# A change to a kernel

A Trainium2 kernel in Tile. Each change is traced through the code before it is run; then its result is given, and at the end why.

## The reference

~~~python
import jax, jax.numpy as jnp
from jax import lax
import numpy as np
D_MODEL = 2048
BATCH = 1
SEQ = 512
DEPTH = 1
CHUNK = 64
PLE_DIM = 256
EPS = 1e-6
ATT_HEAD_DIM = 64
ATT_WIDTH = D_MODEL // 2
ATT_HEADS = ATT_WIDTH // ATT_HEAD_DIM
BAND_CHUNKS = 9
MAX_REL_DIST = 256
GLA_HEADS = 4
GLA_WIDTH = D_MODEL // 2
GLA_DV = GLA_WIDTH // GLA_HEADS
GLA_KEY_WIDTH = GLA_WIDTH // 2
GLA_DK = GLA_KEY_WIDTH // GLA_HEADS
GLA_GATE_RANK = 16
GLA_GATE_TAU = 16.0
MIX_WIDTH = ATT_WIDTH + GLA_WIDTH
IN_SPLITS = (ATT_WIDTH, ATT_WIDTH, ATT_WIDTH,
             GLA_KEY_WIDTH, GLA_KEY_WIDTH,
             GLA_WIDTH, GLA_WIDTH,
             GLA_GATE_RANK)
IN_PROJ_WIDTH = sum(IN_SPLITS)
D_FF = 5632
CONV_WIDTH = 3
kernel_name = "hybrid_chunked_attn_gla_convffn_ple"
def rms_norm(x, w):
    xf = x.astype(jnp.float32)
    y = xf * lax.rsqrt(jnp.mean(xf * xf, axis=-1, keepdims=True) + EPS)
    return (y * w.astype(jnp.float32)).astype(x.dtype)
def split_cols(t, sizes):
    idx = [int(v) for v in np.cumsum(sizes)[:-1]]
    return jnp.split(t, idx, axis=-1)
def rel_pos_bias(table):
    q_idx = jnp.arange(CHUNK) + (BAND_CHUNKS - 1) * CHUNK
    k_idx = jnp.arange(BAND_CHUNKS * CHUNK)
    dist = jnp.clip(q_idx[:, None] - k_idx[None, :], -MAX_REL_DIST, MAX_REL_DIST) + MAX_REL_DIST
    return table[:, dist]
def chunked_band_attention(q, k, v, bias_table):
    B, T, H, hd = q.shape
    nc = T // CHUNK
    pad = (BAND_CHUNKS - 1) * CHUNK
    band = BAND_CHUNKS * CHUNK
    k_pad = jnp.pad(k, ((0, 0), (pad, 0), (0, 0), (0, 0)))
    v_pad = jnp.pad(v, ((0, 0), (pad, 0), (0, 0), (0, 0)))
    bias = rel_pos_bias(bias_table).astype(jnp.float32)[None]
    key_off = jnp.arange(band) - pad
    q_chunks = q.reshape(B, nc, CHUNK, H, hd).transpose(1, 0, 2, 3, 4)
    scale = hd ** -0.5
    neg = jnp.finfo(jnp.float32).min
    def one_chunk(args):
        c, qc = args
        start = c * CHUNK
        kb = lax.dynamic_slice_in_dim(k_pad, start, band, axis=1)
        vb = lax.dynamic_slice_in_dim(v_pad, start, band, axis=1)
        s = jnp.einsum('bqhd,bkhd->bhqk', qc, kb).astype(jnp.float32) * scale + bias
        valid = (start + key_off) >= 0
        s = jnp.where(valid[None, None, None, :], s, neg)
        pr = jax.nn.softmax(s, axis=-1).astype(vb.dtype)
        return jnp.einsum('bhqk,bkhd->bqhd', pr, vb)
    out = lax.map(one_chunk, (jnp.arange(nc), q_chunks))
    return out.transpose(1, 0, 2, 3, 4).reshape(B, T, H * hd)
def gated_linear_attention(q, k, v, log_a):
    B, T, H, dk = q.shape
    dv = v.shape[-1]
    nc = T // CHUNK
    def to_chunks(t):
        return t.reshape(B, nc, CHUNK, H, t.shape[-1]).transpose(0, 1, 3, 2, 4).astype(jnp.float32)
    qc = to_chunks(q) * (dk ** -0.5)
    kc = to_chunks(k)
    vc = to_chunks(v)
    b = jnp.cumsum(to_chunks(log_a), axis=3)
    b_last = b[:, :, :, -1:, :]
    q_dec = qc * jnp.exp(b)
    k_inv = kc * jnp.exp(-b)
    k_to_end = kc * jnp.exp(b_last - b)
    causal = jnp.tril(jnp.ones((CHUNK, CHUNK), dtype=bool))
    attn = jnp.where(causal, jnp.einsum('bnhid,bnhjd->bnhij', q_dec, k_inv), 0.0)
    o_intra = jnp.einsum('bnhij,bnhjv->bnhiv', attn, vc)
    chunk_update = jnp.einsum('bnhjd,bnhjv->bnhdv', k_to_end, vc)
    chunk_decay = jnp.exp(b_last[:, :, :, 0, :])
    def step(S, xs):
        upd, dec = xs
        return dec[..., None] * S + upd, S
    S0 = jnp.zeros((B, H, dk, dv), jnp.float32)
    _, S_prev = lax.scan(step, S0, (chunk_update.transpose(1, 0, 2, 3, 4),
                                    chunk_decay.transpose(1, 0, 2, 3)))
    S_prev = S_prev.transpose(1, 0, 2, 3, 4)
    o_inter = jnp.einsum('bnhid,bnhdv->bnhiv', q_dec, S_prev)
    o = o_intra + o_inter
    return o.transpose(0, 1, 3, 2, 4).reshape(B, T, H, dv)
def causal_depthwise_conv(u, w, bias):
    T = u.shape[1]
    up = jnp.pad(u, ((0, 0), (CONV_WIDTH - 1, 0), (0, 0)))
    y = bias
    for tap in range(CONV_WIDTH):
        y = y + up[:, tap:tap + T] * w[tap]
    return y
def setup_inputs(seed: int = 0) -> dict:
    key = jax.random.key(seed)
    ks = jax.random.split(key, 20)
    f32 = jnp.float32
    def nrm(k, shape, scale):
        return jax.random.normal(k, shape, f32) * scale
    def gain(k, shape):
        return 1.0 + 0.05 * jax.random.normal(k, shape, f32)
    return {
        "x": nrm(ks[0], (BATCH, SEQ, D_MODEL), 1.0),
        "p": nrm(ks[1], (DEPTH, BATCH, SEQ, PLE_DIM), 1.0),
        "norm_mix_w": gain(ks[2], (DEPTH, D_MODEL)),
        "w_in": nrm(ks[3], (DEPTH, D_MODEL, IN_PROJ_WIDTH), D_MODEL ** -0.5),
        "att_rel_bias": nrm(ks[4], (DEPTH, ATT_HEADS, 2 * MAX_REL_DIST + 1), 0.3),
        "w_gla_gate_up": nrm(ks[5], (DEPTH, GLA_GATE_RANK, GLA_KEY_WIDTH), GLA_GATE_RANK ** -0.5),
        "b_gla_gate": nrm(ks[6], (DEPTH, GLA_KEY_WIDTH), 0.5),
        "gla_norm_w": gain(ks[7], (DEPTH, GLA_DV)),
        "w_out": nrm(ks[8], (DEPTH, MIX_WIDTH, D_MODEL), MIX_WIDTH ** -0.5),
        "norm_ffn_w": gain(ks[9], (DEPTH, D_MODEL)),
        "w_ffn_up": nrm(ks[10], (DEPTH, D_MODEL, 2 * D_FF), D_MODEL ** -0.5),
        "w_ffn_conv": nrm(ks[11], (DEPTH, CONV_WIDTH, 2 * D_FF), CONV_WIDTH ** -0.5),
        "b_ffn_conv": nrm(ks[12], (DEPTH, 2 * D_FF), 0.02),
        "w_ffn_down": nrm(ks[13], (DEPTH, D_FF, D_MODEL), D_FF ** -0.5),
        "norm_ple_w": gain(ks[14], (DEPTH, D_MODEL)),
        "w_ple_gate": nrm(ks[15], (DEPTH, D_MODEL, D_MODEL), D_MODEL ** -0.5),
        "w_ple_proj": nrm(ks[16], (DEPTH, PLE_DIM, D_MODEL), PLE_DIM ** -0.5),
        "final_norm_w": gain(ks[17], (D_MODEL,)),
    }
def reference(x, p, norm_mix_w, w_in, att_rel_bias, w_gla_gate_up, b_gla_gate, gla_norm_w,
              w_out, norm_ffn_w, w_ffn_up, w_ffn_conv, b_ffn_conv, w_ffn_down,
              norm_ple_w, w_ple_gate, w_ple_proj, final_norm_w):
    B, T, _ = x.shape
    for i in range(DEPTH):
        h = rms_norm(x, norm_mix_w[i])
        proj = h @ w_in[i]
        q_a, k_a, v_a, q_g, k_g, v_g, r_g, gate_lr = split_cols(proj, IN_SPLITS)
        hs_a = (B, T, ATT_HEADS, ATT_HEAD_DIM)
        y_a = chunked_band_attention(q_a.reshape(hs_a), k_a.reshape(hs_a), v_a.reshape(hs_a),
                                     att_rel_bias[i])
        gate_logit = (gate_lr @ w_gla_gate_up[i] + b_gla_gate[i]).astype(jnp.float32)
        log_a = (jax.nn.log_sigmoid(gate_logit) / GLA_GATE_TAU).reshape(B, T, GLA_HEADS, GLA_DK)
        o_g = gated_linear_attention(q_g.reshape(B, T, GLA_HEADS, GLA_DK),
                                     k_g.reshape(B, T, GLA_HEADS, GLA_DK),
                                     v_g.reshape(B, T, GLA_HEADS, GLA_DV), log_a)
        o_g = rms_norm(o_g.astype(x.dtype), gla_norm_w[i]).reshape(B, T, GLA_WIDTH)
        y_g = o_g * jax.nn.silu(r_g)
        x = x + jnp.concatenate([y_a, y_g], axis=-1) @ w_out[i]
        h = rms_norm(x, norm_ffn_w[i])
        u = causal_depthwise_conv(h @ w_ffn_up[i], w_ffn_conv[i], b_ffn_conv[i])
        u_gate, u_val = jnp.split(u, 2, axis=-1)
        x = x + (jax.nn.gelu(u_gate) * u_val) @ w_ffn_down[i]
        h = rms_norm(x, norm_ple_w[i])
        g = jax.nn.sigmoid(h @ w_ple_gate[i])
        x = x + g * (p[i] @ w_ple_proj[i])
    return rms_norm(x, final_norm_w)
_drawn_inputs = setup_inputs
def setup_inputs(seed=0):
    import zlib
    import numpy as np
    out = dict(_drawn_inputs(seed))
    spreads = {}
    factors = {'gla_norm_w': 2.707, 'b_ffn_conv': 4.21, 'norm_ple_w': 21.289, 'att_rel_bias': 3.219}
    for name, (base, spread) in spreads.items():
        noise = np.random.default_rng([zlib.crc32(name.encode()), seed]).standard_normal(out[name].shape)
        drawn = base * np.exp(spread * noise) if base else spread * noise
        out[name] = __import__('jax').numpy.asarray(drawn.astype(out[name].dtype))
    for name, factor in factors.items():
        out[name] = (out[name] * factor).astype(out[name].dtype)
    return out
~~~

## The kernel

This version passes the check below. Parts that the changes do not touch are left out, as marked.

~~~python
from contextlib import ExitStack
import concourse.bass as bass
import concourse.tile as tile
from concourse import mybir
from concourse.masks import make_identity
from concourse._compat import with_exitstack
F32 = mybir.dt.float32
F32R = mybir.dt.float32r
I32 = mybir.dt.int32
AF = mybir.ActivationFunctionType
ALU = mybir.AluOpType
P = 128
T = 512
D = 2048
# ... lines 15 to 17 left out
TT = T // P
# ... lines 19 to 31 left out
SHIFT = {"v": 32, "pp": 48}
SPLIT = (P, 2096)
# ... lines 34 to 38 left out
def encoder_block(ctx: ExitStack, tc: tile.TileContext, A, out):
# ... lines 40 to 43 left out
    pg = ctx.enter_context(tc.tile_pool(name="pages", bufs=1))
# ... lines 45 to 81 left out
    def page(ring, name, dt=F32, shape=(P, 1024)):
        tags = rings[ring]
        i = counts.get(ring, 0)
        counts[ring] = i + 1
        tag = tags[i % len(tags)]
        return page_pool(tag).tile(list(shape), dt, tag=tag, name=name)
    late = []
    def page_pool(tag):
        return late[0] if tag in LATE else pg
# ... lines 91 to 109 left out
    def split(dst, src):
        nc.scalar.activation(dst[:, 0, :], src, AF.Copy)
        nc.vector.tensor_tensor(dst[:, 1, :], src, dst[:, 0, :].bitcast(F32), ALU.subtract)
# ... lines 113 to 156 left out
    pairs = [pg.tile([P, 2, T], F32, tag=t, name=f"pair_{t}") for t in PAIR_TAGS]
    def filler(pool, n, name, **kw):
        nc.gpsimd.memset(pool.tile([P, n], F32, tag=name, name=name, **kw), 0.0)
    for i in range(3):
        if i:
            filler(pg, 16, f"fill{i}")
        pg.tile(list(SPLIT), F32R, tag=f"w{i}", name="wfirst")
        pg.tile([P, 1024], F32, tag=f"r{i}", name="rfirst")
# ... lines 165 to 169 left out
    def place(kt, half):
        t = first[kt // 4] if half and kt < 8 else front.x["R11" if kt < 8 else "R22" if half else "R21", kt % 8 // 4]
        return t[:, :, kt % 4 * 256:kt % 4 * 256 + 256]
    def load_input(kt):
        if kt == 0:
            nc.sync.dma_start(cols, A["cols"])
        xt = xslot(kt, f"x0_{kt}")
        nc.sync.dma_start(xt, A["x"][kt])
# ... lines 178 to 180 left out
    def vproj(src, c, evict, begins=False, between=None):
        ps = [psum_mm(f"v{c}_{t}") for t in range(TT)]
        for kp in range(KD // 2):
            xs = []
            if begins and kp > 0:
                xs.append(load_input(2 * kp))
            hi, lo = wtile(src[c, kp], f"wv{c}_{kp}", 2 if begins and kp < 2 else 1,
                           (lambda: xs.append(load_input(0))) if begins and kp == 0 else None)
            if begins:
                xs.append(load_input(2 * kp + 1))
# ... lines 191 to 194 left out
            if between is not None:
                between(kp)
            for j in range(2):
# ... lines 198 to 200 left out
                for t in range(TT):
                    x = place(kt, t // 2)
                    sl = slice(t % 2 * P, t % 2 * P + P)
                    nc.tensor.matmul(ps[t], x[:, 0, sl], wh, start=kt == 0, stop=False)
                    nc.tensor.matmul(ps[t], x[:, 0, sl], wl, start=False, stop=False)
                    nc.tensor.matmul(ps[t], x[:, 1, sl], wh, start=False, stop=kt == KD - 1)
        for t in range(TT):
            evict(t, ps[t])
    def first_stats():
        rstd_tok([acc], D, rtok)
# ... lines 211 to 220 left out
    def store_pair(xd, k, a, b, t=None):
        t = (page("x", "tp") if t is None else t).rearrange("p (o t) -> p o t", o=4)
        a0, a1, b0, b1 = a[:, 0:256], a[:, 256:512], b[:, 0:256], b[:, 256:512]
        ops = dict(R11=a0, R21=b0, R22=b1, N1=t[:, 0, :], T3=t[:, 1, :], N2=t[:, 2, :], T4=t[:, 3, :])
        def store(*names):
            for op in names if xd else ():
                store_operand(xd, op, k, ops[op])
        store("R11", "R21", "R22")
        vec.tensor_tensor(ops["N1"], a0, a1, ALU.subtract)
        store("N1")
        vec.tensor_tensor(ops["T3"], b1, a1, ALU.subtract)
        store("T3")
        vec.scalar_tensor_tensor(ops["N2"], ops["N1"], -1.0, b1, ALU.mult, ALU.subtract)
        store("N2")
        vec.scalar_tensor_tensor(ops["T4"], ops["N2"], -1.0, b0, ALU.mult, ALU.subtract)
        store("T4")
        return ops
    X_TAGS = [(op, g) for op in ("R11", "R21", "N2", "N1", "T3", "R22", "T4") for g in range(2)]
    def xtile(op, g, name, dt=F32R):
        pool = xa[0] if X_TAGS.index((op, g)) < 6 else xb[0]
        return pool.tile([P, 2, 1024], dt, tag=f"{op}{g}", name=name)
    mixd = operand_scratch("mix", 8)
# ... lines 243 to 248 left out
    class Stage:
        def __init__(self, name, units, kb, xd, weights, after, sums, edge, last=PLAIN, begin=None, begin_at=0,
                     chained=False, pace=None, late=(), single=False, groups=None):
            self.name, self.kb, self.xd, self.weights, self.after = name, kb, xd, weights, after
            self.begin, self.begin_at, self.pace, self.late = begin, begin_at, pace, late
            self.chained, self.tail, self.quarter = chained, [None, None], None
            self.n = (4, kb - 4 - 2 * chained)
            self.x = {}
            n = len(units)
            self.units = [Unit(self, u, last if i >= n - 2 else PLAIN, edge if i < 2 or i >= n - 2 else sums)
                          for i, u in enumerate(units)]
            for i in range(n):
                self.units[i].pos = i
            if single:
                self.groups = [[self.units[i] for i in g] for g in groups or [(i,) for i in range(n)]]
                return
            self.units[0].first = True
            for i in range(2):
                self.units[i].head = i
                self.units[n - 2 + i].last = i
            self.groups = [self.units[:2]] + [[u] for u in self.units[2:-2]] + [self.units[-2:]]
        def load(self, op, g):
            w = self.n[g] * 256
            t = xtile(op, g, f"{self.name}_{op}{g}")
            self.x[op, g] = t
            nc.sync.dma_start(t[:, 1, :w].bitcast(F32), self.xd[op, g][:, :w])
        def split(self, op, g, body=True, tails=(0, 1)):
            w = self.n[g] * 256
            t = self.x[op, g]
            raw = t[:, 1, :w]
            if body:
                act.activation(t[:, 0, :w], raw.bitcast(F32), AF.Copy)
                vec.tensor_tensor(raw, raw.bitcast(F32), t[:, 0, :w].bitcast(F32), ALU.subtract)
            if self.chained and g == 1:
                for i in tails:
                    c, src = slice(512 + 256 * i, 768 + 256 * i), self.tail[i][op]
                    act.activation(t[:, 0, c], src, AF.Copy)
                    vec.tensor_tensor(t[:, 1, c], src, t[:, 0, c].bitcast(F32), ALU.subtract)
    NEEDS = {"own": ("L11", "L12", "S1", "S3", "L22"), "dma": ("L11", "L12", "S1", "S2*", "S3", "L22"), "dve": ("L11", "L12", "L21", "L22", "S1*", "S2*"),
             "s3": ("L11", "L12", "L21", "L22", "S1*", "S2*")}
    class Unit:
        def __init__(self, stage, u, order, sums):
            self.stage, self.u, self.order, self.sums = stage, u, order, sums
            self.first, self.head, self.last = False, None, None
            self.w, self.tag = {}, {}
            self.kind, self.lead = None, self
            if sums in ("own", "dma"):
                self.uses = dict(L11=2, L12=2, S1=2, S2=2, S3=1, L22=1)
                self.made = {"S2", "S4"}
            else:
                self.uses = dict(L11=3, L12=2, S1=2, S2=2, L21=2, L22=2)
# ... lines 300 to 302 left out
            self.left = dict(A=4, B=1, C=2)
# ... lines 304 to 306 left out
    def retire(tag):
        if tag in free:
            free.remove(tag)
        else:
            retired.append(tag)
    def release(tag):
        if tag in retired:
            retired.remove(tag)
        else:
            free.append(tag)
            issue()
    def raw_page(unit, name):
        unit.tag[name] = free.pop(0)
        t = page_pool(unit.tag[name]).tile([P, 1024], F32, tag=unit.tag[name], name=name.lower())
        unit.w[name] = t
        return t
    def made_page(unit, name):
        wanted.remove((unit, name + "*"))
        return raw_page(unit, name)
    def issue():
        kept, i = 0, 0
        while i < len(wanted):
            unit, name = wanted[i]
            if len(free) <= kept:
                return
            if name[-1] == "*":
                kept += 1
# ... lines 334 to 336 left out
            n = unit.stage.kb * P
            t = raw_page(unit, name)[:, :n]
            src = lambda q: unit.stage.weights(unit.u, q)
            if name[0] == "L":
                nc.sync.dma_start(t, src(name))
            else:
                nc.sync.dma_start(t, src("L21"))
                nc.gpsimd.dma_start(t, src("L22" if name == "S1" else "L11"), accum_op=ALU.add)
    def used(unit, name):
        unit.uses[name] -= 1
        if unit.uses[name] == 0:
            release(unit.tag[name])
    def make(unit, name):
# ... lines 350 to 352 left out
        n = unit.stage.kb * P
        w = lambda q: unit.w[q][:, :n]
        if name == "S1":
            vec.tensor_tensor(made_page(unit, "S1")[:, :n], w("L21"), w("L22"), ALU.add)
            used(unit, "L21")
            used(unit, "L22")
            if unit.sums == "s3":
                unit.made.discard("S3")
                nc.gpsimd.dma_start(w("L21"), w("L11"), accum_op=ALU.add)
                used(unit, "L11")
        elif name == "S2":
            make(unit, "S1")
            if unit.sums == "own":
                unit.w["S2"], unit.tag["S2"] = unit.w["L11"], unit.tag["L11"]
                vec.tensor_tensor(w("L11"), w("L11"), w("S1"), ALU.add)
            else:
                vec.tensor_tensor(made_page(unit, "S2")[:, :n], w("S1"), w("L11"), ALU.add)
                used(unit, "L11")
            used(unit, "S1")
        elif name == "S3":
            make(unit, "S1")
            if "S3" in unit.made or unit.sums == "dve":
                vec.tensor_tensor(w("L21"), w("L21"), w("L11"), ALU.add)
                used(unit, "L11")
# ... lines 377 to 379 left out
    def prep(i, own=None):
        prep_low(prep_high(i, own))
    def prep_high(i, own=None):
        if i >= len(steps):
            return None
        unit, prod = steps[i]
        name = PRODUCTS[prod][0]
        n = unit.stage.kb * P
        make(unit, name)
        if prod == unit.order[0] and unit.sums not in ("own", "dma"):
            make(unit, "S1")
        if i + 1 < len(steps):
            nxt, p = steps[i + 1]
            q = PRODUCTS[p][0]
            if (nxt is unit or nxt.paired) and (q != "S4" or "P6" in nxt.w):
# ... lines 395 to 397 left out
        key = {"S4": "S2"}.get(name, "L21" if name == "S3" and unit.sums not in ("own", "dma") else name)
        raw = unit.w[key]
        if own:
            hi, lo = own
        else:
            both = page("w", "wsplit", F32R, SPLIT)
            at = SHIFT.get(unit.kind, 3)
            hi, lo = both[:, at:at + 1024], both[:, at + 1024:at + 2048]
        act.activation(hi[:, :n], raw[:, :n], AF.Copy)
        unit.w[prod] = hi, lo
# ... lines 408 to 417 left out
    def product(unit, prod, at=None, between=None):
# ... lines 419 to 425 left out
        if unit.kind == "v":
            return value_product(unit, op, unit.banks[b][1], hi, lo, fresh)
        t = unit.banks[b][1][:, 0:256]
        st = unit.stage
        kb = st.kb
        kw = {} if fresh else {"skip_group_check": True}
        for p in range(3):
            for k in range(kb):
                if p * kb + k == at:
                    between()
                x = st.x[op, k // 4][:, p % 2, k % 4 * 256:k % 4 * 256 + 256]
                w = (hi, hi, lo)[p][:, k * P:k * P + P]
                ten.matmul(t, w, x, start=fresh and p == k == 0, stop=p == 2 and k == kb - 1, **kw)
    def value_product(unit, op, t, hi, lo, fresh):
        for j in range(2):
            begin = fresh and j == 0
            kw = {} if begin else {"skip_group_check": True}
            for p in range(3):
                for k in range(4):
                    x = unit.stage.x[op, unit.half][:, p % 2, k * 256 + j * P:k * 256 + j * P + P]
                    w = (hi, hi, lo)[p][:, k * 256:k * 256 + 256]
                    ten.matmul(t[:, j * 256:j * 256 + 256], x, w, start=begin and p == k == 0, stop=p == 2 and k == 3, **kw)
    def value_collect(unit, prod):
# ... lines 449 to 453 left out
        if unit.lead.left[b] == 0:
            banks.append(tag)
        quarter, sign = QUARTERS[prod]
        s, h = int(quarter[1]) - 1, int(quarter[2]) - 1
        if h not in unit.pages:
            unit.pages[h] = page("x" if h else "u", "vo").rearrange("p (j f) -> p j f", j=2)
# ... lines 460 to 469 left out
    def collect(unit, prod):
        if prod == "PP":
            return
        if unit.kind == "v":
# ... lines 474 to 478 left out
        if unit.left[b] == 0:
            banks.append(tag)
        if unit.o is None:
            unit.o = page("u", "u").rearrange("p (s t) -> p s t", s=2)
# ... lines 483 to 491 left out
        if unit.last is not None and unit.stage.quarter and unit.parts[quarter] == 0:
            unit.stage.quarter(unit, quarter)
    x_in = A["x"].rearrange("(s m) p t -> m p s t", s=2)
# ... lines 495 to 498 left out
    def load_x(src, unit):
        unit.xs = page("c", "xs").rearrange("p (s t) -> p s t", s=2)
# ... lines 501 to 504 left out
    def squares(unit, at, c=slice(0, T)):
# ... lines 506 to 514 left out
        return [(at + i, k, lambda f=f, s=s: f(s)) for i, k, f, s in ((0, 2, square, 0), (1, 1, add, 0), (1, 2, square, 1),
# ... lines 516 to 521 left out
    def last_quarter(nxt, col):
        def quarter(unit, name):
# ... lines 524 to 526 left out
            if name == "C11":
                t = page("x", "tp").rearrange("p (o t) -> p o t", o=4)
                nxt().tail[unit.last] = dict(R11=a0, R21=b0, R22=b1, N1=t[:, 0, :], T3=t[:, 1, :], N2=t[:, 2, :], T4=t[:, 3, :])
# ... lines 530 to 534 left out
            def parts():
                if name == "C12":
                    vec.tensor_tensor(t["N1"], a0, a1, ALU.subtract)
                    vec.scalar_tensor_tensor(t["N2"], t["N1"], -1.0, b1, ALU.mult, ALU.subtract)
                    vec.tensor_tensor(t["T3"], b1, a1, ALU.subtract)
                if name == "C21":
                    vec.scalar_tensor_tensor(t["T4"], t["N2"], -1.0, b0, ALU.mult, ALU.subtract)
            agenda[now[0] + 1] += [(1, add), (2, scale)]
            agenda[now[0] + 2].append((1, parts))
        return quarter
    def after_norm(dst, xd, col):
        def after(unit):
            if unit.last is not None:
                return [(1, 0, lambda: nc.sync.dma_start(dst[unit.u], unit.xs))] + squares(unit, 6 + unit.last * 2)
            return [(0, 1, lambda: residual(dst, unit)), (1, 2, lambda: weighted(col, unit)),
                    (2, 1, lambda: store_pair(xd, unit.u, unit.o[:, 0, :], unit.o[:, 1, :]))] + squares(unit, 3)
        return after
    def after_add(dst):
        return lambda unit: [({0: 2, 1: 8}.get(unit.head, 0), 1, lambda: residual(dst, unit))]
    rb2 = rb[:, None, :].broadcast_to([P, 2, T])
    held = {}
    def after_up(unit):
        f = unit.u
        def scale():
            vec.tensor_tensor(unit.o, unit.o, rb2, ALU.mult)
            unit.c = page("c", "cv").rearrange("p (s t) -> p s t", s=2)
# ... lines 561 to 571 left out
        def join():
            ci, k, second = unit.slot
            if second:
                store_pair(gd[ci], k, held[0], unit.c[:, 1, :])
            else:
                held[0] = unit.c[:, 1, :]
        if unit.pos - len(unit.stage.units) in unit.stage.late:
# ... lines 579 to 584 left out
    def load_gate(unit):
        load_x(streams[3], unit)
        unit.pp = page("x", "ppl").rearrange("p (s t) -> p s t", s=2)
        nc.sync.dma_start(unit.pp, ppd[unit.u].rearrange("s p t -> p s t"))
    def after_gate(unit):
        o, xs = unit.o, unit.xs
        return [(0, 1, lambda: vec.tensor_tensor(o, o, rb2, ALU.mult)),
                (0, 2, lambda: act.activation(o, o, AF.Sigmoid)),
                (1, 1, lambda: vec.tensor_tensor(o, o, unit.pp, ALU.mult)),
# ... lines 594 to 596 left out
    stages = [Stage("wo", list(range(8)), 8, mixd, blk2(A["w_out"]), after_norm(streams[1], h2d, nffn), "s3", "dma",
                    begin=lambda u: load_x(streams[0], u), begin_at=6, chained=True)]
    order, f0, slots = [], 0, {}
    for ci, n in enumerate(CHUNKS):
        for k in range(n // 2):
            for second in range(2):
                f = f0 + k + second * n // 2
                order.append(f)
                slots[f] = (ci, k, second)
        f0 += n
    stages.append(Stage("up", order, 8, h2d, lambda f, q: A["w_up"][f + FB * (q[1] == "2"), int(q[2]) - 1], after_up,
                        "own", "own", chained=True, pace=(22, 5.8), late={-3: 2, -2: 6, -1: 12}))
    stages[0].quarter = last_quarter(lambda: stages[4], nffn)
    for u in stages[1].units:
        u.slot = slots[u.u]
    vad, ond = scratch("vad", (8, P, TT, P)), scratch("ond", (4, P, 2, T))
    vgd = scratch("vgd", (4, P, TT, 256))
    ps_ = []
    def product3(po, hi, lo, x, first, last):
        ten.matmul(po, hi, x[:, 0, :], start=first, stop=False)
        ten.matmul(po, hi, x[:, 1, :], start=False, stop=False)
        ten.matmul(po, lo, x[:, 0, :], start=False, stop=last)
    def embedding(unit):
# ... lines 620 to 627 stand in the diff
                product3(pp, hi[:, w], lo[:, w], ps_[0][:, k], k == 0, k == 1)
            act.activation(o[:, i % 2, :], pp, AF.Copy)
# ... lines 630 to 635 stand in the diff
    def attend(unit):
        b, M = unit.u, {}
        o = unit.o
        def tile_(name, cols, dt=F32, tag=None, bufs=1):
            return att[0].tile([P, cols], dt, tag=tag or name, name=name, bufs=bufs)
        def load_e():
            if not bias:
                bias.append(pg.tile([P, 2, T], F32, tag="r7", name="bias"))
            for s in range(2):
                nc.sync.dma_start(bias[0][:, s, :], A["bias"][2 * b + s])
# ... lines 646 to 676 left out
        def soft(h):
            t, at = tile_("sc", 1024, bufs=2), 0
            for s in range(2):
                for i, qt in enumerate(TILES[h]):
                    n = P * (qt + 1)
                    sc = M["sc", s, qt] = t[:, at:at + n]
                    mx = M["mx", s, qt] = tile_("mx", 4, bufs=8)
                    at += n
# ... lines 685 to 710 left out
                    for s in range(2):
                        o = (2 * i + kt) * P
                        ten.matmul(M["y"][s * 64:(s + 1) * 64, qt * P:(qt + 1) * P], M["V"][:, kt, s * 64:(s + 1) * 64],
                                   M["PT"][:, s, o:o + P], start=kt == 0, stop=kt == qt)
        def result():
            if b % 2 == 0:
                ypair[:] = [page("c", "yp").rearrange("p (s t) -> p s t", s=2)]
# ... lines 718 to 724 stand in the diff
        return items
# ... lines 726 to 743 stand in the diff
    def gla_constants():
        gla["minus"] = gt("minus", "minus", TT)
        vec.tensor_scalar(gla["minus"], rtok, -1.0, None, ALU.mult)
        gla["reset"] = reset = gt("reset", "reset")
        nc.gpsimd.memset(reset, 1.0)
        nc.gpsimd.memset(reset.rearrange("p (c j) -> p c j", j=CHUNK)[:, :, 0:1], 0.0)
        gla["causal"] = causal = gla["pool"].tile([P, P], I32, name="causal")
        nc.gpsimd.memset(causal, 1)
        nc.gpsimd.affine_select(causal, causal, pattern=[[1, P]], compare_op=ALU.is_ge, fill=0, base=0, channel_multiplier=-1)
        gla["at"] = gt("attnT", "attnT")
        nc.gpsimd.memset(gla["at"], 0.0)
        gla["up"] = gt("up2", "up2")[0:32]
        nc.sync.dma_start(gla["up"], A["gate_up"])
    by_chunk = lambda x: x.rearrange("p (c j) -> p c j", j=CHUNK)
    each = lambda x: x.rearrange("p (c j) -> p c j", j=1).broadcast_to([P, NCH, CHUNK])
    def gla_head(unit):
        hd, M = unit.u - 16, {}
# ... lines 761 to 776 left out
        def sums():
# ... lines 778 to 798 left out
        def gates_begin():
            i = base[unit]
            for t, k, f in ((0, 0, load_v), (0, 6, logits), (1, 2, softplus), (1, 3, least), (2, 2, logs), (3, 1, sums),
                            (4, 1, powers), (4, 3, falls), (6, 1, decays)):
                agenda[i + t].append((k, f))
# ... lines 804 to 832 left out
        def masked():
            vec.copy_predicated(gla["at"].rearrange("p (t j) -> p t j", j=P),
# ... lines 835 to 847 left out
        def outputs(vb):
            po = M["po", vb] = psum_aux("po")
            for t in range(TT):
                sl = slice(t * P, (t + 1) * P)
                ten.matmul(po[:, sl], M["V"][:, t, vb * P:vb * P + P], gla["at"][:, sl], start=True, stop=t == 0)
                if t > 0:
                    ten.matmul(po[:, sl], M["S"][t][:, vb * P:(vb + 1) * P], M["eb2"][:, sl], start=False, stop=True)
        def evict(vb):
            if vb == 0:
                M["o"] = pg.tile([P, 1024], F32, tag="r7", name="og").rearrange("p (v t) -> p v t", v=2)
# ... lines 858 to 880 left out
        unit.early = gates_begin
# ... lines 882 to 893 left out
    def front_after(unit):
        u = unit.u
        return (attend if u < 8 else after_gates if u < 12 else unit.follow if u < 20 else after_value)(unit)
    def front_weights(u, q):
        s, k = q[1] == "2", int(q[2]) - 1
        if u >= 20:
            return A["w_v_a"][(u - 20) // 2, int(s), k, u % 2]
        if u >= 16:
# ... lines 902 to 910 stand in the diff
            u.kind, u.half, u.c = "v", u.u % 2, (u.u - 20) // 2
            u.pages = {}
# ... lines 913 to 920 stand in the diff
        stages.append(Stage(f"dn{ci}", list(range(8)), n // 2, gd[ci], blk2(A[f"w_dn{ci}"]),
                            after_add(mids[ci + 1]) if ci < 2 else after_norm(streams[3], h3d, nple),
                            "dve", "own", begin=lambda u, s=mids[ci]: load_x(s, u), begin_at=0 if ci else 8, late={}))
    stages.append(Stage("pg", list(range(8)), 8, h3d, blk2(A["w_ple_gate"]), after_gate, "own", "own", last=HALVES,
                        begin=load_gate, begin_at=9, chained=True, pace=(15, 5.3), late={}))
    stages[4].quarter = last_quarter(lambda: stages[8], nple)
# ... lines 927 to 942 stand in the diff
    for a, b in zip(stages[3:], stages[4:]):
        i0 = base[a.units[-1]]
        for n, p in enumerate(PLAIN):
            op = PRODUCTS[p][1]
            for g in range(2):
                start = 2 * n + 2 + g
                if g and b.chained:
                    start = max(start, 5)
# ... lines 951 to 958 stand in the diff
                items = gla_head(u)
# ... lines 960 to 974 stand in the diff
        return raw
    def embedding_split(raw, t):
        ps_[:] = [t.rearrange("p h (k t) -> p k h t", k=2)]
# ... lines 978 to 984 stand in the diff
        late.append(ctx.enter_context(tc.tile_pool(name="late", bufs=1, side="right", reuse_waits="tile")))
        use_rings(BACK_RINGS)
        banks.append("b3")
        free.extend(("r6", "r7", "r8"))
        issue()
        nc.sync.dma_start(cw, A["conv"])
    def more_banks():
# ... lines 992 to 998 stand in the diff
                if st.begin:
                    wait = st.begin_at + 9 * n * (st.name == "dn0") if u.head is not None else 2 * n * (u.last is not None)
                    if st.pace and len(group) == 1:
                        wait = int(st.pace[0] + st.pace[1] * u.pos) - 5 - base[u] + base[st.units[0]]
                    if st.name == "dn0" and u.pos == 2:
                        wait = 5
                    agenda[base[u] + n + wait].append((0, lambda u=u: u.stage.begin(u)))
# ... lines 1006 to 1009 left out
    def reload(i):
        t = xtile(("R11", "R21")[i // 2], i % 2, "x3", F32)
# ... lines 1012 to 1021 left out
    def spare(name):
# ... lines 1023 to 1029 left out
    def add_gated(unit, s, c):
        o, xs = unit.o[:, s, c], unit.xs[:, s, c]
        vec.tensor_tensor(o, o, unit.pp[:, s, c], ALU.mult)
        vec.tensor_tensor(xs, xs, o, ALU.add)
        if unit not in sq_page:
            sq_page[unit] = spare("q").rearrange("p (s t) -> p s t", s=2)
        act.activation(sq_page[unit][:, s, c], xs, AF.Square)
    end = len(steps) - 14
    for n in range(2):
        agenda[end + 2].append((0, lambda n=n: reload(n)))
    agenda[end + 7].append((0, lambda: reload(2)))
    for m in range(4):
        agenda[end + 5 + m].append((2, lambda m=m: weigh(m)))
# ... lines 1043 to 1048 left out
    def rstd_begin(ms):
        n = ms.shape[1]
        w = tp.tile([P, 4 * TT], F32, tag="tok", name="tok", bufs=2)
        vec.tensor_scalar(w[:, 0:n], ms, 1.0 / D, EPS, ALU.mult, ALU.add)
# ... lines 1053 to 1063 left out
    def norm_step(i):
        if i == 11:
            norm["ms"] = mean_square(slice(0, T))
        elif i == 12:
# ... lines 1068 to 1071 left out
        elif i == 13:
            norm["pb"] = psum_aux("pb")
            ten.matmul(norm["pb"], ones, norm["dg"], start=True, stop=True)
        elif i == 14:
# ... lines 1076 to 1079 left out
    xa.append(ctx.enter_context(tc.tile_pool(name="xa", bufs=1, side="right")))
    xb.append(ctx.enter_context(tc.tile_pool(name="xb", bufs=1)))
    for op, g in X_TAGS:
        front.x[op, g] = xtile(op, g, f"in_{op}{g}")
    def operand_sums(k):
        pair = pairs[k]
        for s in range(2):
            nc.scalar.activation(pair[:, s, :], pair[:, s, :], AF.Copy, scale=nmix[:, k + 8 * s:k + 8 * s + 1])
        a0, a1, b0, b1 = (pair[:, i // 2, 256 * (i % 2):256 * (i % 2) + 256] for i in range(4))
# ... lines 1089 to 1093 left out
        for op, src in (("N2", b1), ("N1", a0), ("T3", a1), ("T4", b0)):
            split(front.x[op, k // 4][:, :, k % 4 * 256:k % 4 * 256 + 256], src)
# ... lines 1096 to 1100 left out
    with tc.tile_pool(name="first", bufs=1, side="right") as fp:
        first = [fp.tile([P, 2, 1024], F32R, name=f"first{g}") for g in range(2)]
        for c in range(2):
            def evict(t, ps, c=c):
                v = fp.tile([P, T], F32, tag=f"v{t}", name="vo")
                nc.scalar.activation(v, ps, AF.Copy, scale=rtok[:, t:t + 1])
                nc.sync.dma_start(vgd[2 * c:2 * c + 2, :, t].rearrange("b p v -> p b v"), v.rearrange("p (b v) -> p b v", b=2))
            vproj(A["w_v_g"], c, evict, c == 0, operand_step if c else None)
        gl = page("wr", "wgate_r")
        nc.sync.dma_start(gl[:, :256], A["w_gate"])
        glh = page("w", "glh", F32R, SPLIT)
# ... lines 1112 to 1129 left out
    issue()
    prep(0)
    prep(1)
    pctx.close()
    pp_ = ctx.enter_context(tc.tile_pool(name="banks", bufs=1, space=PSUM, reuse_waits="tile"))
    aux[0] = aux_bank
    actx = ExitStack()
    bias = []
# ... lines 1138 to 1144 stand in the diff
    for e in (vec, act, ten):
        e.on = True
    for i, (unit, prod) in enumerate(steps[:-4]):
        st = unit.stage
        now[0] = i
        todo = sorted(agenda[i], key=lambda x: x[0])
        for k, f in todo:
            if k == 0:
# ... lines 1153 to 1162 left out
        if st.chained and st is not wo:
            norm_step(i - base[st.units[0]])
        if i == len(steps) - 5:
            add_gated(units[-2], both, lo_half)
        if i - len(steps) in EARLY:
            p, op, g = EARLY[i - len(steps)]
            t = xtile(op, g, "last")
            prep(len(steps) + p, (t[:, 0, :], t[:, 1, :]))
        collect(unit, prod)
        if st.chained and st is not wo and unit.head is not None and i == base[unit] + 11:
            norm_root()
        if st is stages[-1] and unit.last is not None:
            if prod == "P4" and unit is units[-2]:
                times_norm(unit, both, lo_half)
        elif prod == unit.order[-1]:
            begin = i + 1
            if st.pace:
                begin = max(begin, base[st.units[0]] + int(st.pace[0] + st.pace[1] * unit.pos))
            if unit.pos - len(st.units) in st.late:
                begin += st.late[unit.pos - len(st.units)]
            for at, k, f in st.after(unit):
                agenda[begin + at].append((k, f))
    def sum_squares(c, parts, ms=None, done=True):
        first = ms is None
# ... lines 1187 to 1191 left out
    def root_begin(ms):
        w = spare("root").rearrange("p (q t) -> p q t", q=4)
        vec.tensor_scalar(w[:, 0], ms, 1.0 / D, EPS, ALU.mult, ALU.add)
# ... lines 1195 to 1208 left out
    u6, u7 = units[-2:]
# ... lines 1210 to 1228 left out
    product(u6, "P3", 15, lambda: ms.update(lo=sum_squares(lo, [acc[:, lo], sq(u7, 0, lo), sq(u7, 1, lo)])))
# ... lines 1230 to 1258 left out
def _blocks(w):
    import numpy as np
    k, m = w.shape
    return np.ascontiguousarray(w.reshape(k // 1024, 8, P, m // P, P).transpose(3, 0, 2, 1, 4).reshape(m // P, k // 1024, P, 1024))
def _vblocks(w):
    import numpy as np
    return np.ascontiguousarray(w.reshape(KD // 2, 2, P, 2, T).transpose(3, 0, 2, 1, 4).reshape(2, KD // 2, P, 1024))
def _layout(x, p, norm_mix_w, w_in, att_rel_bias, w_gla_gate_up, b_gla_gate, gla_norm_w,
            w_out, norm_ffn_w, w_ffn_up, w_ffn_conv, b_ffn_conv, w_ffn_down,
            norm_ple_w, w_ple_gate, w_ple_proj, final_norm_w):
    import numpy as np
    c = np.ascontiguousarray
    cols = lambda v: c(v.reshape(-1, P).T)
    wi = w_in[0]
    a = {
        "x": c(x[0].T).reshape(KD, P, T),
        "p": c(p[0, 0].T).reshape(2, P, T),
        "cols": c(np.concatenate([cols(v) for v in (norm_mix_w[0], norm_ffn_w[0], norm_ple_w[0], final_norm_w,
                                                    b_gla_gate[0], gla_norm_w[0])], axis=1)),
        "gate_up": np.concatenate([w_gla_gate_up[0], w_gla_gate_up[0]], axis=0),
        "w_blk": _blocks(np.concatenate([wi[:, 0:2048], wi[:, 3072:4096], wi[:, 5120:6144]], axis=1)),
# ... lines 1280 to 1286 stand in the diff
        "w_ple_proj": c(w_ple_proj[0].reshape(2, P, 4, 4, P).transpose(2, 1, 3, 0, 4).reshape(4, P, 1024)),
    }
    f0 = 0
    for ci, n in enumerate(CHUNKS):
        wd = w_ffn_down[0][f0 * P:(f0 + n) * P]
        a[f"w_dn{ci}"] = c(wd.reshape(2, n // 2, P, KD, P).transpose(3, 0, 2, 1, 4).reshape(KD, 2, P, n // 2 * P))
        f0 += n
    pos = np.arange(P)[:, None] + (T - P) - np.arange(T)[None, :]
    a["bias"] = c(att_rel_bias[0][:, np.clip(pos, -256, 256) + 256])
    return a
def kernel(**inputs):
# ... lines 1298 to 1300 left out
    arrays = _layout(**{k: np.asarray(v) for k, v in inputs.items()})
    nc = bacc.Bacc("TRN2", target_bir_lowering=False, num_devices=1, dynamic_dma_scratch_size=4096)
    A = {}
    for n, a in arrays.items():
        A[n] = nc.dram_tensor("in_" + n, a.shape, mybir.dt.from_np(a.dtype), kind="ExternalInput").ap()
    out = nc.dram_tensor("out_0", (KD, P, T), F32, kind="ExternalOutput").ap()
    with tile.TileContext(nc) as tc:
        encoder_block(tc, A, out)
    r = run_bass_kernel_spmd(nc, [{"in_" + n: a for n, a in arrays.items()}], core_ids=[0])
    y = r.results[0]["out_0"]
    return np.ascontiguousarray(y.reshape(D, T).T).reshape(1, T, D)
~~~

## The check

Each version is built for the chip and then run in the instruction-level simulator with its race detector on. The run must end, and the outputs must be finite and agree with the reference within bounds. A version can fail by a data race, a semaphore race, a deadlock, NaN or inf, wrong values, a read of memory that it has not written, or a refusal by the build. The simulator fills memory that was never written with NaN and refuses most reads of bytes that still belong to an earlier tile. Tile gives a tile its slot at its first write; tiles of one tag take their slots in the order in which the code first writes them, while other ready work may be reordered; a deadlock over slots is found when the kernel is built. The race detector takes semaphore waits and drains, with what follows from them, as order. Queue order serves between TensorE's matmuls and transposes, except in the row-tile case below; on another engine it does not order a compute instruction's write after an earlier compute instruction's read, whatever the distance. It also counts as data races, when nothing orders them, two engines on one PSUM bank and 32-partition quadrant, reads included; two matmuls from different row tiles of one tiling mode into one bank and quadrant; and two Pool instructions in which different Q7 cores both read or both write the same 16 partitions, the cores being counted from each operand's start partition. A wait on an engine's compute instruction covers its earlier compute instructions. Most reads of SBUF or PSUM bytes last written under another tensor's name are refused, padding included.

## Change 1, to the kernel above

~~~diff
--- before.py
+++ after.py
@@ -620,8 +620,7 @@
         hi, lo = unit.w["PP"]
         for i in range(4):
             if i % 2 == 0:
-                spare = {(0, 2): (pg, "u0"), (1, 2): (late[0], "u3")}.get((unit.u, i))
-                o = (spare[0].tile([P, 1024], F32, tag=spare[1], name="pp_o") if spare else page("c", "pp_o")).rearrange("p (s t) -> p s t", s=2)
+                o = (PP_PAGES[unit.u, i]() if unit.u < 2 else made_page(unit, f"O{i // 2}")).rearrange("p (s t) -> p s t", s=2)
             pp = psum_aux("pp")
             for k in range(2):
                 w = slice((i * 2 + k) * P, (i * 2 + k + 1) * P)
@@ -630,6 +629,8 @@
             if i % 2:
                 m = 4 * unit.u + i - 1
                 nc.scalar.dma_start(ppd[m % 8:m % 8 + 2, m // 8].rearrange("m p t -> p m t"), o)
+                if unit.u >= 2:
+                    release(unit.tag[f"O{i // 2}"])
     TILES = ((3,), (2,), (1, 0))
     att = []
     ypair = []
@@ -718,7 +719,8 @@
             act.activation(ypair[0][:, b % 2, :], M["y"], AF.Copy)
         items = [(1, 1, lambda: vec.tensor_tensor(o, o, rb2, ALU.mult)), (3, 0, load_e), (2, 2, high), (3, 1, low), (4, 1, mask), (5, 0, load_v), (11, 1, result)]
         if b % 2:
-            items.append((12, 1, lambda: store_pair(mixd, b // 2, ypair[0][:, 0, :], ypair[0][:, 1, :])))
+            items.append((12, 1, lambda: store_pair(mixd, b // 2, ypair[0][:, 0, :], ypair[0][:, 1, :])) if b < 7 else
+                         (12, 6, lambda: tails.__setitem__(0, store_pair(None, 0, ypair[0][:, 0, :], ypair[0][:, 1, :]))))
         for h in range(3):
             items += [(t + h, k, lambda f=f, h=h: f(h)) for t, k, f in (
                 (5, 6, scores), (6, 1, soft), (7, 1, normal), (7, 5, turn), (8, 1, evict), (8, 4, values))]
@@ -726,18 +728,20 @@
     tails = [None, None]
     def load_heads(unit):
         g = unit.u - 8
-        unit.M = {"on": page("x" if g < 2 else "c", "on").rearrange("p (s t) -> p s t", s=2)}
+        unit.M = {"on": page("x" if g < 3 else "c", "on").rearrange("p (s t) -> p s t", s=2)}
         nc.sync.dma_start(unit.M["on"], ond[g])
     def after_gates(unit):
         g, M = unit.u - 8, unit.M
         def times():
             vec.tensor_tensor(unit.o, unit.o, M["on"], ALU.mult)
         def pair():
-            ops = store_pair(mixd if g < 2 else None, 4 + g, unit.o[:, 0, :], unit.o[:, 1, :])
-            if g >= 2:
-                tails[g - 2] = ops
+            ops = store_pair(mixd if g < 3 else None, 3 + g, unit.o[:, 0, :], unit.o[:, 1, :])
+            if g == 3:
+                tails[1] = ops
         return [(0, 1, lambda: vec.tensor_tensor(unit.o, unit.o, rb2, ALU.mult)),
-                (0, 2, lambda: act.activation(unit.o, unit.o, AF.Silu)), (1, 1, times), (1, 3, pair)]
+                (0, 2, lambda: act.activation(unit.o, unit.o, AF.Silu))] + (
+                    [(4, 1, times), (5, 1, pair)] if g < 2 else [(1, 1, times), (1, 3, pair)] if g == 2 else
+                    [(0, 3, times), (0, 4, pair)])
     gla = {}
     def gt(name, tag, cols=T):
         return gla["pool"].tile([P, cols], F32, tag=tag, name=name)
@@ -902,9 +906,9 @@
             return A["w_blk"][16 + u - 16 + 4 * s, k]
         j = {"1": u, "2": 8 + u}[q[1]] if u < 8 else 24 + 2 * (u - 8) + (q[1] == "2")
         return A["w_blk"][j, int(q[2]) - 1]
-    linear = Stage("in", [16, 20, 21, 17, 22, 23, 18, 8, 19], 8, None, front_weights, front_after, "own", "own", single=True,
-                   groups=((0,), (1, 2), (3,), (4, 5), (6,), (7,), (8,)))
-    front = Stage("in", [0, 1, 2, 3, 4, 5, 6, 7, 9, 10, 11], 8, None, front_weights, front_after, "dma", "dma", single=True)
+    linear = Stage("in", [16, 20, 21, 17, 22, 23, 18, 8, 19, 9], 8, None, front_weights, front_after, "own", "own", single=True,
+                   groups=((0,), (1, 2), (3,), (4, 5), (6,), (7,), (8,), (9,)))
+    front = Stage("in", [0, 1, 2, 3, 4, 5, 6, 7, 10, 11], 8, None, front_weights, front_after, "dma", "dma", single=True)
     linear.x = front.x
     for u in linear.units:
         if u.u >= 20:
@@ -913,8 +917,9 @@
             if u.half:
                 u.lead = linear.units[u.pos - 1]
                 u.banks = u.lead.banks
-    embed = Stage("pp", [0, 1, 2, 3], 8, None, lambda u, q: A["w_ple_proj"][u], lambda u: [], "dma", "dma", single=True)
-    for u in embed.units:
+    embed, embed_up, embed_pg = (Stage("pp", us, 8, None, lambda u, q: A["w_ple_proj"][u], lambda u: [], "dma", "dma", single=True)
+                                 for us in ([0, 1], [2], [3]))
+    for u in embed.units + embed_up.units + embed_pg.units:
         u.order, u.uses, u.made, u.kind = ("PP",), dict(L11=1), set(), "pp"
     mids = streams[1:3] + [scratch("x2d_", (8, P, 2, T)), streams[3]]
     for ci, n in enumerate(CHUNKS):
@@ -927,16 +932,20 @@
     stages[0].tail = tails
     stages[:0] = [linear, front, embed]
     wo = stages[3]
-    units = [u for st in stages for u in st.units]
+    pp_tile = lambda pool, tag: pool.tile([P, 1024], F32, tag=tag, name="pp_o")
+    PP_PAGES = {(0, 0): lambda: pp_tile(late[0], "c2"), (0, 2): lambda: pp_tile(pg, "u1"),
+                (1, 0): lambda: pp_tile(late[0], "c1"), (1, 2): lambda: pp_tile(late[0], "c2")}
+    sequence = stages[:4] + [embed_up] + stages[4:8] + [embed_pg] + stages[8:]
+    units = [u for st in sequence for u in st.units]
     steps = []
     base = {}
-    for st in stages:
+    for st in sequence:
         for group in st.groups:
             base[group[0]] = base[group[-1]] = len(steps)
             steps += [(u, p) for p in group[0].order for u in group]
             for u in group:
                 u.paired = len(group) > 1
-            need = [[(u, name) for name in (NEEDS[u.sums] if u.stage is not embed else ("L11",))] for u in group]
+            need = [[(u, name) for name in (NEEDS[u.sums] if u.kind != "pp" else ("L11",) if u.u < 2 else ("O0*", "O1*", "L11"))] for u in group]
             wanted += [e for es in zip(*need) for e in es]
     agenda = [[] for _ in range(len(steps) + 60)]
     now = [0]
@@ -951,8 +960,15 @@
                 at = 2 * n + (11 if g else 8)
                 if g and b.chained and op in ("R21", "T4"):
                     at = max(at, 14 if op == "R21" else 15)
+                if b.chained and (op, g) == ("T3", 1):
+                    start, at = 16, 19
+                elif b.chained and at > 15:
+                    at += 1
                 agenda[i0 + start].append((0, lambda b=b, op=op, g=g: b.load(op, g)))
                 agenda[i0 + at].append((3, lambda b=b, op=op, g=g: b.split(op, g)))
+        if b.chained:
+            agenda[i0 + 7].append((0, lambda: raws.update(p=embedding_load(page("c", "pT")))))
+            agenda[i0 + 11].append((1, lambda: embedding_split(raws["p"], xtile("T3", 1, "ps"))))
     for st in (linear, front):
         for u in st.units:
             if 16 <= u.u < 20:
@@ -960,15 +976,17 @@
                 u.follow = lambda unit, items=items: items
                 u.early()
             elif 8 <= u.u < 12:
-                agenda[base[u] + (3, 3, 6, 3)[u.u - 8]].append((0, lambda u=u: load_heads(u)))
+                agenda[base[u] + (3, 3, 3, 6)[u.u - 8]].append((0, lambda u=u: load_heads(u)))
     i0 = base[front.units[-1]]
     for n, p in enumerate(PLAIN):
         op = PRODUCTS[p][1]
         for g in range(2):
             kept = (op, g) == ("T3", 1)
-            agenda[i0 + (14 if kept else n + 1)].append((0, lambda op=op, g=g: wo.load(op, g)))
-            agenda[i0 + (16 if kept else n + 4)].append((3, lambda op=op, g=g: wo.split(op, g, True, (0,) if g else ())))
-        at, k = ((9, 1), (9, 1), (10, 1), (12, 1), (16, 3), (14, 3), (15, 3))[n]
+            agenda[i0 + (11 if kept else n + 1 + g)].append((0, lambda op=op, g=g: wo.load(op, g)))
+            agenda[i0 + (13 if kept else n + 5)].append((3, lambda op=op, g=g: wo.split(op, g, True, ())))
+        at = (7, 7, 8, 9, 13, 10, 11)[n]
+        agenda[i0 + at].append((3.5, lambda op=op: wo.split(op, 1, False, (0,))))
+        at, k = ((8, 1), (8, 1), (9, 1), (10, 1), (13, 3.6), (12, 3), (13, 3.6))[n]
         agenda[i0 + at].append((k, lambda op=op: wo.split(op, 1, False, (1,))))
     def embedding_load(raw):
         nc.sync.dma_start(raw.rearrange("p (k t) -> p k t", k=2), A["p"].rearrange("k p t -> p k t"))
@@ -978,7 +996,7 @@
         act.activation(t[:, 0, :], raw, AF.Copy)
         vec.tensor_tensor(t[:, 1, :], raw, t[:, 0, :].bitcast(F32), ALU.subtract)
     raws = {}
-    agenda[i0 + 2].append((0, lambda: raws.update(p=embedding_load(page("c", "pT")))))
+    agenda[i0 + 2].append((0, lambda: raws.update(p=embedding_load(pg.tile([P, 1024], F32, tag="r7", name="pT")))))
     agenda[i0 + 5].append((1, lambda: embedding_split(raws["p"], xtile("T3", 1, "ps"))))
     def attention_done():
         actx.close()
@@ -992,7 +1010,7 @@
         aux_tags[:] = ["b6", "b7"]
         banks.extend(("b4", "b5"))
     agenda[base[front.units[7]] + 7 + 12].append((5, attention_done))
-    agenda[i0 + 11].append((0, more_banks))
+    agenda[i0 + 9].append((0, more_banks))
     for st in stages:
         for group in st.groups:
             for n, u in enumerate(group):
@@ -1138,7 +1156,7 @@
     def open_attention():
         gctx.close()
         att.append(actx.enter_context(tc.tile_pool(name="att", bufs=1, side="right", reuse_waits="tile")))
-    agenda[base[front.units[0]] + 9].append((1.5, open_attention))
+    agenda[base[front.units[0]] + 8].append((1.5, open_attention))
     agenda[base[linear.units[-1]]].append((0, lambda: retire("c0")))
     use_rings(FRONT_RINGS)
     counts["u"] = 1
@@ -1280,7 +1298,7 @@
         "w_v_a": c(wi[:, 2048:3072].reshape(2, 2, 4, P, 2, 2, 256).transpose(4, 5, 0, 1, 3, 2, 6).reshape(2, 2, 2, 2, P, 1024)),
         "w_v_g": _vblocks(wi[:, 4096:5120]),
         "w_gate": c(wi[:, 6144:6160].reshape(KD, P, 16).transpose(1, 0, 2).reshape(P, KD * 16)),
-        "w_out": _blocks(w_out[0].reshape(8, 2, P, D).transpose(1, 0, 2, 3).reshape(D, D)),
+        "w_out": _blocks(w_out[0].reshape(8, 2, P, D)[[0, 1, 2, 4, 5, 6, 3, 7]].transpose(1, 0, 2, 3).reshape(D, D)),
         "w_up": _blocks(w_ffn_up[0]),
         "conv": c(np.concatenate([w_ffn_conv[0], b_ffn_conv[0][None]], axis=0).reshape(4, 2 * FB, P).transpose(2, 1, 0)),
         "w_ple_gate": _blocks(w_ple_gate[0]),
~~~

### Trace

1. Hunks in order.
 - `embedding`: `PP_PAGES` for u 0 and 1, `made_page(unit, "O0"/"O1")` for u 2 and 3, with a `release` after the store.
 - `attend`: b = 7 fills `tails[0]` at priority 6 instead of storing `mixd` 3.
 - `load_heads`/`after_gates`: g < 3 goes to `mixd` 3+g, g = 3 to `tails[1]`; new delays.
 - Stages: u 9 moves from `front` to `linear`; `embed` is split into [0,1], [2], [3].
 - `sequence` replaces `stages` for steps; `need` gains O0*, O1*.
 - Loads and splits of chained stages shift, with a reload of `p` into tag T31.
 - wo loads and tails are retimed; pT moves to tag r7; `more_banks` goes to i0+9 and `open_attention` to +8.
 - `w_out` rows are permuted.

2. Does the K order agree? Pair blocks become [0,1,2,4,5,6,3,7]. `mixd` k = 0..2 holds attention pairs 0..2 (b = 1, 3, 5). k = 3, 4, 5 holds g = 0, 1, 2, whose `w_out` blocks are 4, 5, 6. Positions 6 and 7 are the tails at columns 512 and 768: attention pair 3 and g = 3, blocks 3 and 7. `self.n = (4, kb - 4 - 2 * chained)` gives (4, 2). Operand and weight orders match.

3. Step arithmetic. `front` is now 0..7, 10, 11 with seven steps each. Take i0 = base of u 11: base of u 7 is i0-14, u 10 is i0-7, embed is at i0+7 and i0+8, wo at i0+9. `attention_done` at base7+19 falls on i0+5, priority 5.

4. Are the tails set before they are read? u 7 ends at i0-8, so its items start at i0-7; item 12 is i0+5, priority 6, after `attention_done`. The first tail 0 split is i0+7 at 3.5. u 11 ends at i0+6 and `pair` runs at i0+7, priority 4, after `times` at 3. The first tail 1 split is i0+8. Tail splits by op are at 7/8, 7/8, 8/9, 9/10, 13/13, 10/12, 11/13; bodies are at n+5 or 13, priority 3, hence no later. Paired wo products fall at i0+9+2n: 9, 11, 13, 15, 17, 19, 21. All precede use.

5. Are the `mixd` stores traced before the loads? g = 2 ends at i0-1, so `pair` is at i0+1, priority 3, into k = 5, group 1. Group 1 loads start at n+1+1, that is i0+2 at the earliest. Group 0 needs k = 0..3: b = 5 stores at i0-9, and g = 0 far earlier. Program order is right, and Tile derives the waits.

6. u 9 in `linear`. The linear bases are 0, 7, 21, 28, 42, 49, 56, 63. u 9 loads `ond[1]` at 66, while its head (u 17) ended at step 28. The follow items are left out, but u 8, unchanged, leaves a comparable distance. `times` and `pair` for u 8 come at 60 and 61, before u 9's first "u" page at 63; u 9's come at 74 and 75, before u 1's page at 77. Even a two-tag ring would hold. `open_attention` at front+8 precedes the first `high` at front+9, and is later relative to the GLA work than before.

7. pT in r7. Bias is loaded for b = 7 at i0-4; the last `soft` is i0+1, and pT is written at i0+2 and read by `embedding_split` at i0+5, priority 1. Only afterwards, at priority 5, does `free.extend(("r6", "r7", "r8"))` hand r7 to weights. Bodies that read bias are partly left out, but nothing shown reads it later. Closed by priority 1 against 5.

8. T31 around embed: front's T3 product is i0+4, ps is written at i0+5 and read at i0+7 and i0+8, and wo's load comes at i0+11. For wo to up, with i0 now wo's last pair: T3 products at i0+8 and 9, ps at 11, `embed_up` at 14, load at 16, split at 19, up's T3 product at 15+8 = 23. Other chained splits moved by 1 still precede 15+2n. dn2 to pg follows the same arithmetic.

9. Page p for the later embeds: "c" at i0+7, read at i0+11. Wo's u 6 and u 7 take theirs at i0 and i0+3. If the ring had three tags, pT would take u 5's; u 5 ended at i0-1 and its squares begin at i0+3, so its last `xs` reads should be near i0+5. The ring sizes are left out.

10. PP output pages. `made_page` removes (unit, "O0*") and (unit, "O1*"), both placed in `wanted` ahead of L11. `issue` returns if `len(free) <= kept`, so two pages stay reserved when L11 is issued. i = 0 and 1 use O0, i = 2 and 3 use O1, each released after its store was traced. All later uses are ordered by Tile.

11. Is `ppd` written before `load_gate`? u 2 writes m = 8..11 and u 3 writes m = 12..15. `embed_pg` comes right before pg and the first gate load is nine steps into pg.

12. u pages counted from 1: 16 takes 1, a pair 2, 17 takes 3, a pair 4, 18 takes 5, and so on to u 10 at 17 and u 11 at 18. With a two-tag front ring u 11 holds u0 and u 10 held u1, free after i0+1; `PP_PAGES[0, 2]` takes u1. The choices c2, u1, c1, c2 avoid c0, which fits `retire("c0")` giving it to the front "c" ring and thus to `ypair`, live until i0+10. `on` for g = 3 is a back-ring page, read at i0+7. The ring tuples are left out, so the tag order cannot be proved; nothing printed conflicts.

13. PSUM: `more_banks` at i0+9 is wo's first step, as before; b3 arrives at i0+5, b4 and b5 at i0+9, after embed's aux tiles. Bank sharing between engines is ordered by Tile.

14. Attributes: the new embeds get `order`, `uses`, `made` and `kind`; `paired` and `base` come from `sequence`. Closures over `raws` and `embedding_load` resolve at call time.

15. No fault is found. The riskiest new access is the tails living in ring pages through i0+13, with front and back ring tags unseen; next is r7, closed by priority 1 against 5. A failure would most likely be a slot deadlock. The forecast is a pass.

Verdict before the run: it passes the check (chance of passing: 71 in 100).

### Result

The version passed the check. It also gave the right result on a Trainium2 chip.

## Why change 1 passed

A near version produced NaN or inf:

~~~text
NonfiniteError: mix_R110_116 has 32768 nan elements, 25%
~~~

From that version to this one (the hunks that bear on the fault; 2 others are left out):

~~~diff
--- before.py
+++ after.py
@@ -720,5 +720,6 @@
         items = [(1, 1, lambda: vec.tensor_tensor(o, o, rb2, ALU.mult)), (3, 0, load_e), (2, 2, high), (3, 1, low), (4, 1, mask), (5, 0, load_v), (11, 1, result)]
         if b % 2:
-            items.append((12, 1, lambda: store_pair(mixd, b // 2, ypair[0][:, 0, :], ypair[0][:, 1, :])))
+            items.append((12, 1, lambda: store_pair(mixd, b // 2, ypair[0][:, 0, :], ypair[0][:, 1, :])) if b < 7 else
+                         (12, 6, lambda: tails.__setitem__(0, store_pair(None, 0, ypair[0][:, 0, :], ypair[0][:, 1, :]))))
         for h in range(3):
             items += [(t + h, k, lambda f=f, h=h: f(h)) for t, k, f in (
@@ -735,10 +736,10 @@
             vec.tensor_tensor(unit.o, unit.o, M["on"], ALU.mult)
         def pair():
-            ops = store_pair(mixd if g < 2 else None, 4 + g, unit.o[:, 0, :], unit.o[:, 1, :])
-            if g >= 2:
-                tails[g - 2] = ops
+            ops = store_pair(mixd if g < 3 else None, 3 + g, unit.o[:, 0, :], unit.o[:, 1, :])
+            if g == 3:
+                tails[1] = ops
         return [(0, 1, lambda: vec.tensor_tensor(unit.o, unit.o, rb2, ALU.mult)),
                 (0, 2, lambda: act.activation(unit.o, unit.o, AF.Silu))] + (
-                    [(4, 1, times), (5, 1, pair)] if g < 2 else [(1, 1, times), (6, 1, pair)] if g == 2 else
+                    [(4, 1, times), (5, 1, pair)] if g < 2 else [(1, 1, times), (1, 3, pair)] if g == 2 else
                     [(0, 3, times), (0, 4, pair)])
     gla = {}
@@ -979,5 +983,5 @@
         for g in range(2):
             kept = (op, g) == ("T3", 1)
-            agenda[i0 + (11 if kept else n + 1)].append((0, lambda op=op, g=g: wo.load(op, g)))
+            agenda[i0 + (11 if kept else n + 1 + g)].append((0, lambda op=op, g=g: wo.load(op, g)))
             agenda[i0 + (13 if kept else n + 5)].append((3, lambda op=op, g=g: wo.split(op, g, True, ())))
         at = (7, 7, 8, 9, 13, 10, 11)[n]
@@ -1295,5 +1299,5 @@
         "w_v_g": _vblocks(wi[:, 4096:5120]),
         "w_gate": c(wi[:, 6144:6160].reshape(KD, P, 16).transpose(1, 0, 2).reshape(P, KD * 16)),
-        "w_out": _blocks(w_out[0].reshape(8, 2, P, D).transpose(1, 0, 2, 3).reshape(D, D)),
+        "w_out": _blocks(w_out[0].reshape(8, 2, P, D)[[0, 1, 2, 4, 5, 6, 3, 7]].transpose(1, 0, 2, 3).reshape(D, D)),
         "w_up": _blocks(w_ffn_up[0]),
         "conv": c(np.concatenate([w_ffn_conv[0], b_ffn_conv[0][None]], axis=0).reshape(4, 2 * FB, P).transpose(2, 1, 0)),
~~~

The risk was a `mixd` block loaded before its store is traced. Moving u 9 out of `front` leaves two gate units, not three, after u 7. So i0, the base of u 11, is base7+14 instead of base7+21, and b = 7's item at `(12, 1, ...)` moves from i0-2 to i0+5, priority 1.

The near version still stored `mixd` 3 there, while `wo.load` for group 0 ran at i0+n+1, priority 0. For n up to 4 the load came first and read DRAM not yet written. The message fits: 32768 = 128 × 256 is one block of the four in group 0, 25% of 128 × 1024. That it is block 3 of R11 is likely, because `PLAIN` is left out.

Here `3 + g` puts g = 0 into block 3. Its `pair` runs at step 61, and the loads start at i0+1 = 134. Attention pair 3 becomes `tails[0]` at i0+5 and is first split at i0+7. `n + 1 + g` puts group 1 loads at i0+2 or later, after g = 2's store at i0+1. The `w_out` permutation matches the new order.

The rule comes from the code and the message: Tile keeps the traced order of a store and a load of the same bytes, while other ready work may be reordered, so a load traced before its store gets the old bytes.

The trace in hindsight. Step 5 decided it: it sets the stores of k = 0..3 and 5 against the group loads, the very fault of the near version, and step 4 does the same for the tails. Step 2 rightly closed the row permutation.

One slip, in step 6: "its head (u 17) ended at step 28". Base 21 with seven steps ends at 27; nothing depends on it.

Steps 6, 7, 9 and 12 rested partly on left-out lines (follow items, bias readers, ring tuples). The pass settles for this build the slot-order doubt of step 12 and the page doubt of step 9. Step 15 named ring pages as the riskiest access; the near run shows that the block 3 order was a real one.

To carry over. When units are removed between a producer and a stage whose loads are scheduled from a later base, recompute the producer's store step against every load of that scratch block, priorities included.
